# A change to a kernel

A Trainium2 kernel in raw Bass. Each change is traced through the code before it is run; then its result is given, and at the end why.

## The inputs

From the reference program:

~~~python
D_MODEL = 2048
BATCH = 1
SEQ = 256
DEPTH = 2
HEAD_DIM = 128
MIX_WIDTH = 2048
Q_BLOCK = 128
ROPE_THETA = 10000.0
EPS = 1e-6
MASKED = -1e30
FORCED = 1e9
NSA_HEADS = 8
NSA_KV_GROUPS = 2
NSA_CMP_LEN = 32
NSA_CMP_STRIDE = 16
NSA_CMP_HIDDEN = 256
NSA_SEL_LEN = 64
NSA_SEL_TOPN = 16
NSA_WINDOW = 512
DIFF_HEADS = 4
DIFF_QK_DIM = 64
DIFF_V_DIM = 128
DSA_HEADS = 12
DSA_KV_HEADS = 4
IDX_HEADS = 16
IDX_DIM = 64
DSA_TOPK_MAX = 256
MEM_HEADS = 4
MEM_LEN = 256
EVEN_SPLITS = (
    NSA_HEADS * HEAD_DIM,
    6 * NSA_KV_GROUPS * HEAD_DIM,
    NSA_HEADS * 3,
    NSA_HEADS * HEAD_DIM,
    DIFF_HEADS * 2 * DIFF_QK_DIM,
    DIFF_HEADS * 2 * DIFF_QK_DIM,
    DIFF_HEADS * DIFF_V_DIM,
    DIFF_HEADS * DIFF_V_DIM,
    MEM_HEADS * HEAD_DIM,
    MEM_HEADS * HEAD_DIM,
)
EVEN_IN = sum(EVEN_SPLITS)
ODD_IN = sum(ODD_SPLITS)
N_MIXERS = 2
N_ATTN_LAYERS = (DEPTH + N_MIXERS - 1) // N_MIXERS
N_RNN_LAYERS = DEPTH // N_MIXERS
GRID_W = 64
N_KV_HEADS = 4
CONV_W = 4
def setup_inputs(seed=0):
    out = dict(first_inputs(seed))
    for name, value in second_inputs(seed + 1).items():
        if name != "x":
            out[name + "_2"] = value
    return out
def setup_inputs(seed=0):
    import zlib
    import numpy as np
    out = dict(_drawn_inputs(seed))
    spreads = {}
    factors = {'mem_norm_gain': 8.0,
     'mem_qk_gain': 8.0,
     'nsa_qk_gain': 8.0,
     'diff_qk_gain': 4.472,
     'diff_lambda': 5.586,
     'diff_subln_gain': 4.977,
     'dsa_qk_gain': 8.0,
     'norm_mix_2': 3.554,
     'norm_ffn_2': 2.804,
     'attn_q_gain_2': 8.0,
     'attn_k_gain_2': 8.0,
     'rnn_b_a_2': 49.386,
     'rnn_b_i_2': 36.29,
     'rnn_conv_b_2': 3.407}
    for name, (base, spread) in spreads.items():
        noise = np.random.default_rng([zlib.crc32(name.encode()), seed]).standard_normal(out[name].shape)
        drawn = base * np.exp(spread * noise) if base else spread * noise
        out[name] = __import__('jax').numpy.asarray(drawn.astype(out[name].dtype))
    for name, factor in factors.items():
        out[name] = (out[name] * factor).astype(out[name].dtype)
    return out
~~~

## The kernel

This version passes the check below. Parts that the changes do not touch are left out, as marked.

~~~python
import math
from contextlib import ExitStack
import numpy as np
import concourse.bass as bass
import concourse.mybir as mybir
F32 = mybir.dt.float32
F32R = mybir.dt.float32r
BF16 = mybir.dt.bfloat16
ACT = mybir.ActivationFunctionType
ALU = mybir.AluOpType
AX = mybir.AxisListType.X
P = 128
T = 256
MT = T // P
D = 2048
# ... lines 16 to 18 left out
DH = 128
NSA_H, NSA_G = 8, 2
NSA_R = NSA_H // NSA_G
DIFF_H, DIFF_D = 4, 64
MEM_H = 4
DSA_H, DSA_G = 12, 4
# ... lines 25 to 27 left out
CMP_LEN, CMP_STRIDE, CMP_HID = 32, 16, 256
NCMP = (T - CMP_LEN) // CMP_STRIDE + 1
D_FF = 5632
FT = D_FF // P
CHUNK = 512
RAW = 4
GRAN = 2048
HALF = GRAN // 2
HL = 4
RNN_BLOCKS, RNN_W = 8, 256
# ... lines 38 to 43 left out
GROW = dict(mem=0, nsa=512, diff=1024, subln=1152, dsa=1280, aq=1536, ak=1664, lam=1792)
GROWS = 2048
GC_NORM, GC_MEM, GC_MIX, GC_FFN, GC_N = 0, 32, 48, 80, 112
RC_CONVW, RC_CONVB, RC_BA, RC_BI, RC_LAM, RC_N = 0, 64, 80, 112, 144, 176
CT = {}
# ... lines 49 to 52 left out
    CT[_name] = _at
    _at += _n
CT_N = _at
# ... lines 56 to 81 left out
class Signal:
    def __init__(self, ctx, nc, name, step=1):
        self.sem = ctx.enter_context(nc.semaphore(name))
        self.base = 0
        self.step = step
    def at(self, n):
        return (self.base + n) * self.step
    def advance(self, n):
        self.base += n
    def mark(self):
        return Mark(self.sem, self.base, self.step)
class Mark:
    def __init__(self, sem, base, step):
        self.sem, self.base, self.step = sem, base, step
    def at(self, n):
        return (self.base + n) * self.step
class Chain:
    def __init__(self, ctx, nc, name):
        self.sem = ctx.enter_context(nc.semaphore(name))
        self.count = 0
# ... lines 102 to 107 left out
def build(nc, i, out):
    ctx = ExitStack()
    with ctx:
# ... lines 111 to 115 left out
        def take(name, shape, dt=F32, offset=None):
            size = int(np.prod(shape[1:])) * mybir.dt.size(dt) if hasattr(mybir.dt, "size") else int(np.prod(shape[1:])) * (2 if dt == BF16 else 4)
            off = place[0] if offset is None else offset
            t = nc.alloc_sbuf_tensor_at(name, shape, dt, offset=off)
            if offset is None:
                place[0] += (size + 31) // 32 * 32
            return t, off
        e.X, _ = take("resid", [P, MT, D])
        e.AH, a_off = take("act_hi", [P, KT, T], F32R)
        e.AL, _ = take("act_lo", [P, KT, T], F32R)
        e.RAW = [take(f"weights{s}", [P, GRAN])[0] for s in range(RAW)]
# ... lines 127 to 131 left out
        e.PR, p_off = take("proj", [P, MT, EVEN_IN])
        e.KV, _ = take("mem_kv", [P, 2, MT, 1024])
        kv_off = _
        e.CT, _ = take("shape_consts", [P, CT_N])
        e.G, _ = take("gain_rows", [P, GROWS])
        e.GC, _ = take("gain_cols", [P, GC_N])
        e.RC, _ = take("rnn_cols", [P, RC_N])
        e.PET, _ = take("cmp_pos_cols", [P, 64])
        e.W2, _ = take("cmp_w2", [P, 2, 2, DH])
        e.STAT, _ = take("stats", [P, 512])
        e.HSQ, e_off = take("head_squares", [P, MT * CHUNK])
        e.KCT, _ = take("cmp_k_t", [P, 64])
        e.VC, _ = take("cmp_v", [64, DH])
        e.CB, _ = take("causal_bf16", [P, P], BF16)
        e.IB, _ = take("ident_bf16", [P, P], BF16)
        e.NB, nb_off = take("topk_bias_bf16", [P, MT, T], BF16)
        e.LAM, _ = take("lambda", [P, 8])
# ... lines 149 to 156 stand in the diff
        e.QT, _ = take("heads_t", [P, 32, T], F32, a_off)
        e.HT, _ = take("ffn_hidden_t", [P, FT, T], F32, p_off)
        e.GATE, _ = take("ffn_gate", [P, MT, CHUNK], F32, p_off + FT * T * 4)
        e.HID, _ = take("ffn_hidden", [P, MT, CHUNK], F32, p_off + FT * T * 4 + MT * CHUNK * 4)
        e.HH, _ = take("ffn_hidden_hi", [P, 4, T], F32R, a_off)
        e.HLO, _ = take("ffn_hidden_lo", [P, 4, T], F32R, a_off + 4096)
        e.XY, _ = take("rnn_xy", [P, MT, 2 * D], F32, p_off)
        e.XBT, _ = take("rnn_xb_t", [P, KT, T], F32, p_off + 32768)
        e.XC, _ = take("rnn_conv", [P, KT, T], F32, a_off)
        e.HF, _ = take("rnn_forward", [P, KT, T], F32, a_off + 16384)
        e.RA, _ = take("rnn_decay", [P, KT, T], F32, p_off)
        e.RTH = [take(f"rnn_gate{h}", [P, KT, T], F32, off)[0] for h, off in enumerate((w_off, p_off + 16384))]
        e.RIX = [take(f"rnn_input{h}", [P, KT, T], F32, off)[0] for h, off in enumerate((w_off + 16384, p_off + 32768))]
        e.RSQ, _ = take("rnn_decay_squared", [P, 2, 2, T], F32, p_off + 49152)
        e.YBT, _ = take("rnn_gelu_t", [P, KT, T], F32, kv_off)
        e.PS = ctx.enter_context(nc.psum_tensor("psum", [P, 8, 512], F32))
        e.JUNK, _ = take("squares", [P, 1, D], BF16, e_off)
# ... lines 174 to 176 left out
        e.s_used = Signal(ctx, nc, "s_used")
# ... lines 178 to 186 left out
        e.s_turned = Signal(ctx, nc, "s_turned")
        e.s_ahi = Signal(ctx, nc, "s_ahi")
# ... lines 189 to 204 left out
        e.s_setup = Signal(ctx, nc, "s_setup")
# ... lines 206 to 216 left out
        e.s_radicand = Signal(ctx, nc, "s_radicand")
        e.s_rooted = Signal(ctx, nc, "s_rooted")
# ... lines 219 to 235 stand in the diff
        flow = Flow(e)
        flow.add(Gemm, evac="resid", prep=gated)
        flow.add(Gemm, evac="proj", prep=Norm(e, e.X[:], GC_NORM + KT, lead=CHUNK_LEAD), post=odd_heads(e))
        flow.emit()
        gated = odd_mixer(e)
        flow = Flow(e)
        flow.add(Gemm, evac="resid", prep=gated)
        flow.add(Gemm, evac="proj", prep=Norm(e, e.X[:], GC_MIX, lead=CHUNK_LEAD), post=gqa_heads(e))
        flow.emit()
        turned = gqa_mixer(e)
        flow = Flow(e)
        flow.add(Gemm, evac="resid", prep=turned)
        flow.add(FfnUp, prep=Norm(e, e.X[:], GC_FFN, lead=CHUNK_LEAD))
        flow.add(FfnDown)
        flow.add(Gemm, evac="xy", prep=Norm(e, e.X[:], GC_MIX + KT, lead=HALF_LEAD))
        flow.emit()
        rnn_mixer(e)
        flow = Flow(e)
        flow.add(Gemm, evac="resid")
        flow.add(FfnUp, prep=Norm(e, e.X[:], GC_FFN + KT, lead=CHUNK_LEAD))
# ... lines 256 to 266 stand in the diff
    gate, up, down = [], [], []
    for layer in range(2):
        gate.append(dense(i["ffn_w_gate_2"][layer], D_FF))
        up.append(dense(i["ffn_w_up_2"][layer], D_FF))
# ... lines 271 to 277 stand in the diff
    queue += [dense(i["w_out"][0], D), dense(i["odd_w_in"][0], ODD_IN), dense(i["w_out"][1], D)]
    queue += [dense(i["attn_w_qkv_2"][0], 3072), dense(i["attn_w_o_2"][0], D)]
# ... lines 280 to 283 left out
def load(e, sp, g, dst, src, k=None):
    slot = k
    free = (g - RAW + 1) * 2
    if not isinstance(g, int) or free > 0:
        sp.wait_ge(e.s_lo.sem, free)
    sp.dma_start(dst, src).then_inc(e.s_load[slot].sem, 16)
def rnn_granule(e, g8, wa, wi):
    return [w[d, g8].rearrange("(i p) j -> p i j", p=P) for w in (wa, wi) for d in range(2)]
def prefetch(e, sp):
    if not e.queue:
        return
    gm, g0 = e.queue[0], e.gran
    for q in range(4):
        if "rnn" in gm:
            sp.wait_ge(e.s_lo.sem, (g0 + q - RAW + 1) * 2)
            for part, src in enumerate(rnn_granule(e, q, *gm["rnn"])):
# ... lines 300 to 308 stand in the diff
    for s in (e.s_hi, e.s_used, e.s_lo):
        s.advance(2 * n)
# ... lines 311 to 315 left out
class Flow:
    def __init__(self, e):
        self.e, self.stages = e, []
    def add(self, kind, **args):
        prev = self.stages[-1] if self.stages else None
        stage = kind(self.e, prev, **args)
        if prev is not None:
            prev.next = stage
        self.stages.append(stage)
# ... lines 325 to 328 left out
            def _(sp):
                for stage in self.stages:
                    stage.sync(sp)
                prefetch(e, sp)
            @block.scalar
            def _(act):
                for stage in self.stages:
                    stage.scalar(act)
            @block.vector
            def _(dve):
                for stage in self.stages:
                    stage.vector(dve)
            @block.gpsimd
            def _(pool):
                for stage in self.stages:
                    stage.pool(pool)
            @block.tensor
            def _(pe):
                for stage in self.stages:
                    stage.tensor(pe)
class Stage:
    def __init__(self, e, prev, granules, prep=None):
        self.e, self.prev, self.next, self.prep = e, prev, None, prep
        self.g0, self.granules = e.gran, granules
        self.hi, self.lo, self.used = e.s_hi.mark(), e.s_lo.mark(), e.s_used.mark()
        self.load = [s.mark() for s in e.s_load]
        if prep is not None:
            prep.follow(prev)
        end_granules(e, granules)
    def fetched(self, j):
        return self.prev is None and isinstance(j, int) and j < 4
    def split_hi(self, act, j, slot, rounds, n=GRAN):
        e = self.e
        act.wait_ge(self.load[slot].sem, self.load[slot].at(rounds))
        for b in range(2):
            free = self.used.at(j * 2 + b - HL + 1)
            if not isinstance(j, int) or free > 0:
                act.wait_ge(self.used.sem, free)
            e.nc.scalar.activation(e.WH[(2 * slot + b) % HL][:, 0:n // 2], e.RAW[slot][:, b * n // 2:(b + 1) * n // 2],
                                   ACT.Copy).then_inc(self.hi.sem, 1)
    def split_lo(self, dve, j, slot, n=GRAN):
        e = self.e
        for b in range(2):
            s = (2 * slot + b) % HL
# ... lines 373 to 378 stand in the diff
        pass
# ... lines 380 to 393 stand in the diff
        if prep is not None:
            prep.end()
        if post is not None:
            post.end()
    def banks(self, c):
        at = 2 * ((self.first_bank + c) % 2)
        return slice(at, at + 2)
    def ready(self):
        return [(self.evac.sem, self.evac.at(q + 1)) for q in range(4)]
    def sync(self, sp):
# ... lines 404 to 409 stand in the diff
        e, w = self.e, self.widths[c]
        eng.wait_ge(self.used.sem, self.used.at(c * 8 + 8))
        src = e.PS[:, self.banks(c), 0:w]
        if self.kind in ("proj", "xy", "kv"):
# ... lines 414 to 428 stand in the diff
        if self.kind != "resid":
            self.evacuate(act, self.last)
# ... lines 431 to 433 left out
    def scalar(self, act):
        mine = self.kind != "resid"
        prep, post = self.prep, self.post
        for c, w in enumerate(self.widths):
            for q in range(4):
# ... lines 439 to 446 left out
                    prep.after_hi(act, q)
                if c > 0 and post is not None:
# ... lines 449 to 454 stand in the diff
                for q in range(4):
                    post.scalar(act, self.last, q)
    def vector(self, dve):
        mine = self.kind == "resid"
        prep, post = self.prep, self.post
        for c, w in enumerate(self.widths):
            for q in range(4):
# ... lines 462 to 469 left out
                    prep.after_lo(dve, q)
                if post is not None:
# ... lines 472 to 477 stand in the diff
                for q in range(4):
# ... lines 479 to 485 stand in the diff
        e, prep = self.e, self.prep
        if prep is not None:
            prep.before_tensor(pe)
        for c, w in enumerate(self.widths):
            banks = self.banks(c)
# ... lines 491 to 497 stand in the diff
                    wh, wl = (x[(2 * q + b) % HL][:, 0:2 * w].rearrange("p (k n) -> p k n", n=w) for x in (e.WH, e.WL))
# ... lines 499 to 505 left out
                    last.then_inc(self.used.sem, 1)
                if c == 0 and prep is not None:
# ... lines 508 to 565 stand in the diff
                             (GROW["nsa"], DH, DH ** -0.5), (GROW["diff"], DIFF_D, DIFF_D ** -0.5),
                             (GROW["dsa"], DH, DH ** -0.5), (GROW["aq"], DH, DH ** -0.5),
                             (GROW["subln"], DH, 1.0 - LAMBDA_INIT)):
                ch(dve, nc.vector.tensor_scalar(e.G[:, at:at + n], e.G[:, at:at + n], float(f), None, ALU.mult))
# ... lines 570 to 583 stand in the diff
        self.final = prev.ready()
        self.out = e.s_out.mark()
        e.s_out.advance(4)
    def sync(self, sp):
        e = self.e
        dst = e.out[0].rearrange("(m p) d -> p m d", p=P)
        for q in range(4):
            cols = slice(q * CHUNK, (q + 1) * CHUNK)
            sp.wait_ge(*self.final[q])
            sp.dma_start(dst[:, :, cols], e.X[:, :, cols]).then_inc(self.out.sem, 16)
        sp.wait_ge(self.out.sem, self.out.at(4))
    def scalar(self, act):
        self.prev.carry_scalar(act)
    def vector(self, dve):
        self.prev.carry_vector(dve)
# ... lines 599 to 609 stand in the diff
    def __init__(self, e, tile, lead=None):
        self.e, self.tile, self.lead = e, tile, lead
        self.banks = tuple(range(8)) if lead is None else lead.banks
        self.turned, self.ahi, self.alo = e.s_turned.mark(), e.s_ahi.mark(), e.s_alo.mark()
        self.final = None
# ... lines 615 to 619 left out
    def turn(self, pe, q):
# ... lines 621 to 632 left out
    def before_tensor(self, pe):
# ... lines 634 to 647 stand in the diff
            self.turn_hi(act, self.lead.late_halves[q])
    def early_hi(self, act, q):
# ... lines 650 to 656 stand in the diff
            self.turn_lo(dve, self.lead.late_halves[q])
# ... lines 658 to 660 left out
    def pool(self, pool):
        pass
    def turn_hi(self, act, q):
        e = self.e
        for b in (2 * q, 2 * q + 1):
            act.wait_ge(self.turned.sem, self.turned.at(b + 1))
            src = e.PS[:, self.banks[b], :]
# ... lines 668 to 674 left out
    def turn_lo(self, dve, q):
        e = self.e
        for b in (2 * q, 2 * q + 1):
            dve.wait_ge(self.ahi.sem, self.ahi.at(b + 1))
            src = e.PS[:, self.banks[b], :]
# ... lines 680 to 691 left out
class Norm(Turn):
# ... lines 693 to 699 stand in the diff
    def ready(self, pe, k):
        if k % 4 == 0:
            pe.wait_ge(*self.final[k // 4])
    def after_hi(self, act, q):
# ... lines 704 to 710 stand in the diff
                act.wait_ge(self.square.sem, self.square.at(m))
            e.nc.scalar.activation(e.JUNK[:, 0, :], self.src[:, m, :], ACT.Square, accum_out=self.ss[:, m:m + 1]).then_inc(self.square.sem, 1)
# ... lines 713 to 715 left out
    def after_lo(self, dve, q):
        super().after_lo(dve, q)
        e = self.e
        if q == 3:
            dve.wait_ge(self.square.sem, self.square.at(MT))
            e.nc.vector.tensor_scalar(self.ms, self.ss, 1.0 / D, EPS, ALU.mult, ALU.add).then_inc(self.mean.sem, 1)
# ... lines 722 to 727 left out
class Gated(Turn):
    def __init__(self, e, parts):
        tiles = [val + t * P for val, gate, w in parts for t in range(w // P)]
        super().__init__(e, lambda k, m: e.PR[:, m, tiles[k]:tiles[k] + P])
        self.gate, self.pooled = e.s_gate.mark(), e.s_pool.mark()
        self.pieces = [(val + t, gate + t) for val, gate, w in parts for t in range(0, w, CHUNK)]
# ... lines 734 to 739 left out
    def apply(self, eng, piece, signal):
# ... lines 741 to 743 left out
        eng.tensor_tensor(y, y, e.PR[:, :, gate:gate + CHUNK], ALU.mult).then_inc(signal.sem, 1)
    def pool(self, pool):
        self.apply(self.e.nc.gpsimd, len(self.pieces) - 1, self.pooled)
# ... lines 747 to 751 left out
    def end(self):
        super().end()
# ... lines 754 to 773 stand in the diff
            for job in jobs:
# ... lines 775 to 780 left out
    def runs(self, c0, w):
        out, at = [], c0
# ... lines 783 to 796 left out
        at = 64 + (job["index"] % 8 * 3 + kind) * 16
        return self.e.STAT[:, at:at + n]
    def scalar(self, act, c, q):
        e = self.e
        jobs = self.of(c)
        if q == 1 and jobs:
            act.wait_ge(self.evac.sem, self.evac.at(c + 1))
# ... lines 804 to 811 left out
        if q == 3:
            for job in jobs:
                act.wait_ge(self.hmean.sem, self.hmean.at(job["index"] + 1))
                e.nc.scalar.activation(self.stat(job, 1), self.stat(job, 0), ACT.Sqrt).then_inc(self.hroot.sem, 1)
    def vector(self, dve, c, q):
        e = self.e
        ch = e.v_chain
        if q == 0:
            for job in self.of(c - 1):
                h, w = job["v"].shape[2:]
                gain = e.G[:, job["gain"]:job["gain"] + w].unsqueeze(1).unsqueeze(1).to_broadcast([P, MT, h, w])
                e.nc.vector.tensor_tensor(job["v"], job["v"], gain, ALU.mult).then_inc(self.hnorm.sem, 1)
        for job in self.of(c):
# ... lines 825 to 830 left out
            if q == 3:
                dve.wait_ge(self.hroot.sem, self.hroot.at(job["index"] + 1))
# ... lines 833 to 835 left out
    def pool(self, pool):
        e = self.e
        ch = e.p_chain
        mult = lambda out, a, b: e.nc.gpsimd.tensor_tensor(out, a, b, ALU.mult)
        for jobs in self.chunks:
            for job in jobs:
                if job["rot"] is None:
                    continue
                if job["gain"] is None:
                    pool.wait_ge(self.evac.sem, self.evac.at(job["chunk"] + 1))
                else:
                    pool.wait_ge(self.hnorm.sem, self.hnorm.at(job["index"] + 1))
# ... lines 848 to 865 left out
def even_heads(e):
    c = EVEN
    return Heads(e, [(c["q"], NSA_H, DH, GROW["nsa"], ROPE),
                     (c["ks"], NSA_G, DH, GROW["nsa"] + 2 * DH, ROPE),
                     (c["kw"], NSA_G, DH, GROW["nsa"] + 3 * DH, ROPE),
# ... lines 871 to 877 stand in the diff
    c = ODD
    return Heads(e, [(c["iq"], IDX_H, IDX_D, None, ROPE64),
                     (c["ik"], 1, IDX_D, None, ROPE64),
# ... lines 881 to 887 stand in the diff
                 None, 0, [], (GQA_H + 2 * GQA_G) * DH)
# ... lines 889 to 896 left out
        def _(act):
            nc.scalar.activation(sq.rearrange("p (m h d) -> p m h d", m=MT, h=h), v, ACT.Square).then_inc(e.s_square.sem, 1)
            act.wait_ge(e.s_mean.sem, e.s_mean.at(1))
            nc.scalar.activation(root, mean, ACT.Sqrt).then_inc(e.s_root.sem, 1)
# ... lines 901 to 915 left out
def turn_tiles(e, tiles, dst, beside=None):
    nc = e.nc
    shared = 2 if beside is None else 1
    groups = [tiles[j:j + 4] for j in range(0, len(tiles), 4)]
    with nc.Block() as block:
        @block.tensor
        def _(pe):
            for b, group in enumerate(groups):
                if b >= 8:
                    s = (e.s_ahi, e.s_alo)[b % shared]
                    pe.wait_ge(s.sem, s.at((b - 8) // shared + 1))
                for j, t in enumerate(group):
                    last = nc.tensor.transpose(e.PS[:, b % 8, j * P:(j + 1) * P], t, e.CT[:, 0:P])
                last.then_inc(e.s_turned.sem, 1)
        @block.scalar
        def _(act):
            for b in range(0, len(groups), shared):
                act.wait_ge(e.s_turned.sem, e.s_turned.at(b + 1))
                n = len(groups[b]) * P
                nc.scalar.activation(dst[:, b * 512:b * 512 + n], e.PS[:, b % 8, 0:n], ACT.Copy).then_inc(e.s_ahi.sem, 1)
        @block.vector
        def _(dve):
            if beside is not None:
                beside(dve)
            for b in range(1, len(groups) if beside is None else 0, 2):
                dve.wait_ge(e.s_turned.sem, e.s_turned.at(b + 1))
                n = len(groups[b]) * P
                nc.vector.tensor_copy(dst[:, b * 512:b * 512 + n], e.PS[:, b % 8, 0:n]).then_inc(e.s_alo.sem, 1)
# ... lines 944 to 947 left out
def attention(e, steps):
    nc = e.nc
    n = len(steps)
    TURN, VALUES = 2, 4
    BUF = 3
    EBUF = 4
    S = lambda j: e.PS[:, j % BUF, 0:T]
# ... lines 955 to 958 left out
    col = lambda kind, j: e.STAT[:, kind * 64 + j:kind * 64 + j + 1]
# ... lines 960 to 1029 left out
                        dve.wait_ge(e.s_stored.sem, e.s_stored.at(j - s["add"] + 1))
                        ins = nc.vector.scalar_tensor_tensor(s["dst"], O(j), r, s["dst"], ALU.mult, ALU.add)
                    else:
                        ins = nc.vector.tensor_scalar(s["dst"], O(j), r, None, ALU.mult)
# ... lines 1034 to 1042 left out
def causal_steps(e, q, k, v, dst, add, factor, bias=None):
# ... lines 1044 to 1047 left out
        out.append(dict(q=q[:, m * P:(m + 1) * P], k=k[:, 0:nk * P], v=[v[:, t, :] for t in range(nk)], mask=mask,
                        dst=dst[:, m, :], add=MT if add else 0, factor=factor(m)))
# ... lines 1050 to 1053 left out
def heads(view, at, n, w=DH):
    return view[:, :, at:at + n * w].rearrange("p m (h d) -> p m h d", h=n)
# ... lines 1056 to 1058 left out
    kv = e.KV[:, 0]
    compress(e)
    cols = [c["q"] + h * DH for h in range(NSA_H)] + [c["bq"] + h * DH for h in range(DIFF_H)] + \
# ... lines 1062 to 1069 left out
        dst = pr[:, :, c["q"] + h * DH:c["q"] + (h + 1) * DH]
# ... lines 1071 to 1075 left out
        dst = pr[:, :, c["bq"] + h * DH:c["bq"] + (h + 1) * DH]
        for comp in range(2):
            rows = slice(comp * DIFF_D, (comp + 1) * DIFF_D)
            steps += causal_steps(e, e.QT[rows, at_bq + h, :], e.QT[rows, at_bk + h, :], pr[:, :, c["bv"] + h * DH:c["bv"] + (h + 1) * DH],
                                  dst, comp == 1, lambda m, comp=comp: e.LAM[:, 5:6] if comp else None)
# ... lines 1081 to 1089 left out
    gm = e.queue.pop(0)
# ... lines 1091 to 1094 left out
    kc, sq, t = e.SCR[0:64, 2304:2432], e.SCR[0:64, 2432:2560], e.SCR[0:64, 2560:2816]
# ... lines 1096 to 1099 left out
        def _(sp):
            g0 = e.gran
            for q in range(4):
                load(e, sp, g0 + 4 + q, e.RAW[q][:].rearrange("p (k n) -> p k n", n=CMP_HID), gm["second"](0, q), q)
            e.gran += 8
            prefetch(e, sp)
            e.gran -= 8
# ... lines 1107 to 1186 left out
def compressed_attention(e):
    nc = e.nc
    c = EVEN
    S = lambda m: e.PS[:, m, 0:256].rearrange("p (r g c) -> p r g c", r=NSA_R, g=NSA_G)
    EC = lambda m: e.SCR[:, m * 256:(m + 1) * 256]
    used = lambda m: EC(m).rearrange("p (r g c) -> p r g c", r=NSA_R, g=NSA_G)[:, :, :, 0:NCMP]
# ... lines 1193 to 1220 left out
        def _(act):
            for m in range(MT):
                act.wait_ge(e.s_negmax.sem, e.s_negmax.at(m + 1))
                nc.scalar.activation(used(m), used(m), ACT.Exp).then_inc(e.s_exp.sem, 1)
            for m in range(MT):
                act.wait_ge(e.s_pturned.sem, e.s_pturned.at(m + 1))
                nc.scalar.activation(ECT(m), e.PS[0:64, 2 + m, :], ACT.Copy).then_inc(e.s_pcopied.sem, 1)
# ... lines 1228 to 1258 left out
    kv = e.KV[:, 1]
    acc = index_scores(e)
    cols = [c["q"] + h * DH for h in range(DSA_H)] + [c["mq"] + h * DH for h in range(MEM_H)] + [c["k"] + g * DH for g in range(DSA_G)]
# ... lines 1262 to 1281 left out
        def _(dve):
            for a in range(2):
                nc.vector.tensor_copy(twice[:, :, a, :], pr[:, :, c["ik"]:c["ik"] + IDX_D])
            w = pr[:, :, c["iw"]:c["iw"] + IDX_H]
            nc.vector.tensor_scalar(w, w, IDX_H ** -0.5 * IDX_D ** -0.5, None, ALU.mult)
    turn_tiles(e, [pr[:, m, c["iq"] + j * P:c["iq"] + (j + 1) * P] for j in range(8) for m in range(MT)] +
               [twice[:, m].rearrange("p a d -> p (a d)") for m in range(MT)], e.QT[:].rearrange("p a t -> p (a t)"))
# ... lines 1289 to 1497 left out
    def __init__(self, e, prev):
        self.src = e.queue.pop(0)["down"]
        self.n = FT // 4
        super().__init__(e, prev, FT)
        self.evac = e.s_evac.mark()
        e.s_evac.advance(2)
        e.parity = 0
# ... lines 1505 to 1568 left out
    def add(self, dve, h):
        e = self.e
        dve.wait_ge(self.used.sem, self.used.at(2 * FT - 2 + 2 * h))
        for m in range(MT):
            x = e.X[:, m, h * 2 * CHUNK:(h + 1) * 2 * CHUNK]
            b = self.BANK[m][h]
            ins = e.nc.vector.tensor_tensor(x, x, e.PS[:, b:b + 2, :].rearrange("p b n -> p (b n)"), ALU.add)
        ins.then_inc(self.evac.sem, 1)
# ... lines 1577 to 1722 left out
        def _(pool):
            for g, (n, d) in enumerate(groups):
                pool.wait_ge(e.s_sigmoid.sem, e.s_sigmoid.at(2 * g + 2))
                nc.gpsimd.tensor_tensor(mine(e.RIX, g), mine(e.RIX, g), of(e.XC, n), ALU.mult).then_inc(e.s_input.sem, 1)
# ... lines 1727 to 1820 left out
~~~

## The check

Each version is built for the chip and then run in the instruction-level simulator with its race detector on. The run must end, and the outputs must be finite and agree with the reference within bounds. A version can fail by a data race, a semaphore race, a deadlock, NaN or inf, wrong values, a read of memory that it has not written, or a refusal by the build. The simulator fills memory that was never written with NaN and refuses most reads of bytes that still belong to an earlier tile.

## Change 1, to the kernel above

~~~diff
--- before.py
+++ after.py
@@ -149,8 +149,9 @@
         e.RS, _ = take("rstd", [P, MT])
         e.CMB, _ = take("cmp_bias", [P, MT, NCMP])
         e.RP, _ = take("rnn_rates", [P, 6, 32])
-        e.ROT, _ = take("rotation_temps", [P, 2, CHUNK // 2])
+        e.ROT, rot_off = take("rotation_temps", [P, 2, CHUNK // 2])
         assert place[0] <= 229368, place[0]
+        e.ROWS, _ = take("const_rows", [P, 3, P], F32, rot_off)
         e.SCR, _ = take("scratch", [P, 4 * GRAN], F32, w_off)
         e.PROBS, _ = take("probs", [P, 4, T], F32, w_off)
         e.PROBST, _ = take("probs_t", [P, 4, T], F32, w_off + 4 * T * 4)
@@ -219,17 +220,21 @@
         e.s_scanned = Signal(ctx, nc, "s_scanned")
         e.s_summed = Signal(ctx, nc, "s_summed")
         e.s_const = Signal(ctx, nc, "s_const", 16)
-        e.s_mem = Signal(ctx, nc, "s_mem", 16)
-        e.s_x = Signal(ctx, nc, "s_x", 16)
+        e.s_ident = Signal(ctx, nc, "s_ident", 16)
+        e.s_gains = Signal(ctx, nc, "s_gains", 16)
+        e.s_gturned = Signal(ctx, nc, "s_gturned")
+        e.s_gcopied = Signal(ctx, nc, "s_gcopied")
+        e.s_mem = [Signal(ctx, nc, f"s_mem{q}", 16) for q in range(4)]
+        e.s_x = [Signal(ctx, nc, f"s_x{q}", 16) for q in range(4)]
         e.s_rows = Signal(ctx, nc, "s_rows", 16)
         e.s_out = Signal(ctx, nc, "s_out", 16)
         e.v_chain, e.a_chain, e.p_chain = (Chain(ctx, nc, f"s_{n}_chain") for n in ("vector", "scalar", "pool"))
         e.gran = 0
         e.parity = 0
         e.queue = plan(e)
-        load_constants(e)
         flow = Flow(e)
-        flow.add(Gemm, evac="kv", prep=Norm(e, e.PR[:, :, 0:D], GC_MEM, loaded=e.s_mem))
+        flow.add(First)
+        flow.add(Gemm, evac="kv", prep=Norm(e, e.PR[:, :, 0:D], GC_MEM, loaded=e.s_mem, lead=STREAM), beside=Constants(e))
         flow.add(Gemm, evac="proj", prep=Norm(e, e.X[:], GC_NORM, loaded=e.s_x, lead=CHUNK_LEAD), post=even_heads(e))
         flow.emit()
         gated = even_mixer(e)
@@ -256,11 +261,14 @@
         flow.add(FfnDown)
         flow.add(Store)
         flow.emit()
+def even_width(cols):
+    return 2 * -(-cols // (2 * -(-cols // CHUNK)))
 def plan(e):
     i = e.i
     def dense(w, cols):
         v = w.rearrange("(q k p) n -> p q k n", p=P, k=4)
-        return dict(cols=cols, view=lambda c, q, n=CHUNK: v[:, q, :, bass.ds(c * CHUNK, n)])
+        width = even_width(cols)
+        return dict(cols=cols, width=width, view=lambda c, q, n=width: v[:, q, :, bass.ds(c * width, n)])
     def compress(w):
         v = w.rearrange("(q k p) n -> p q k n", p=P, k=8)
         return dict(cols=CMP_HID, view=lambda c, q, n=CMP_HID: v[:, q, :, :])
@@ -271,7 +279,7 @@
         down.append(i["ffn_w_down_2"][layer].rearrange("(k p) n -> p k n", p=P))
     wa, wi = i["rnn_w_a_2"][0], i["rnn_w_i_2"][0]
     kv = i["mem_w_kv"].rearrange("l (q k p) n -> l p q k n", p=P, k=4)
-    queue = [dict(cols=2048, view=lambda c, q, n=CHUNK: kv[c // 2, :, q, :, c % 2 * CHUNK:c % 2 * CHUNK + n])]
+    queue = [dict(cols=2048, width=CHUNK, view=lambda c, q, n=CHUNK: kv[c // 2, :, q, :, c % 2 * CHUNK:c % 2 * CHUNK + n])]
     queue += [dense(i["even_w_in"][0], EVEN_IN)]
     cmp_keys, cmp_values = (compress(i["nsa_cmp_w1"][0, j]) for j in range(2))
     queue += [dict(cmp_keys, second=cmp_values["view"])]
@@ -300,9 +308,9 @@
                 sp.dma_start(e.RAW[q][:, part * 512:(part + 1) * 512].rearrange("p (i j) -> p i j", i=2),
                              src).then_inc(e.s_load[q].sem, 16)
         else:
-            w = min(CHUNK, gm["cols"])
-            src = gm["view"](0, q, w)
-            load(e, sp, g0 + q, e.RAW[q][:].rearrange("p (k n) -> p k n", n=w), src, q)
+            w = min(gm.get("width", CHUNK), gm["cols"])
+            k = GRAN // CMP_HID if w == CMP_HID else 4
+            load(e, sp, g0 + q, e.RAW[q][:, 0:k * w].rearrange("p (k n) -> p k n", n=w), gm["view"](0, q, w), q)
 def arrived(e, eng, slot, rounds):
     eng.wait_ge(e.s_load[slot].sem, e.s_load[slot].at(rounds))
 def end_granules(e, n):
@@ -373,6 +381,9 @@
             dve.wait_ge(self.hi.sem, self.hi.at(j * 2 + b + 1))
             e.nc.vector.tensor_tensor(e.WL[s][:, 0:n // 2], e.RAW[slot][:, b * n // 2:(b + 1) * n // 2],
                                       e.WH[s][:, 0:n // 2].bitcast(F32), ALU.subtract).then_inc(self.lo.sem, 1)
+    banked = True
+    def before_load(self, sp, j):
+        pass
     def pool(self, pool):
         pass
     def carry_scalar(self, act):
@@ -380,14 +391,17 @@
     def carry_vector(self, dve):
         pass
 class Gemm(Stage):
-    def __init__(self, e, prev, evac, prep=None, post=None):
+    def __init__(self, e, prev, evac, prep=None, post=None, beside=None):
         gm = e.queue.pop(0)
+        self.beside = beside
         self.view = gm["view"]
-        self.widths = [min(CHUNK, gm["cols"] - c) for c in range(0, gm["cols"], CHUNK)]
+        self.width = gm["width"]
+        self.widths = [min(self.width, gm["cols"] - c) for c in range(0, gm["cols"], self.width)]
         n = len(self.widths)
         super().__init__(e, prev, 4 * n, prep)
         self.kind, self.post, self.last = evac, post, n - 1
-        self.first_bank = e.parity if prev is not None else 0
+        self.behind = prev is not None and prev.banked
+        self.first_bank = e.parity if self.behind else 0
         e.parity = (self.first_bank + n) % 2
         self.evac = e.s_evac.mark()
         e.s_evac.advance(n)
@@ -404,6 +418,8 @@
         e = self.e
         for c, w in enumerate(self.widths):
             for q in range(4):
+                if self.prev is not None:
+                    self.prev.before_load(sp, 4 * c + q)
                 if not self.fetched(4 * c + q):
                     load(e, sp, self.g0 + 4 * c + q, e.RAW[q][:, 0:4 * w].rearrange("p (k n) -> p k n", n=w), self.view(c, q, w), q)
     def evacuate(self, eng, c):
@@ -414,15 +430,15 @@
             if self.kind == "kv":
                 dst = e.KV[:, c // 2][:, :, c % 2 * CHUNK:c % 2 * CHUNK + w]
             else:
-                dst = dict(proj=e.PR, xy=e.XY)[self.kind][:, :, c * CHUNK:c * CHUNK + w]
+                dst = dict(proj=e.PR, xy=e.XY)[self.kind][:, :, c * self.width:c * self.width + w]
             if self.prep is not None and c == 0:
                 eng.wait_ge(self.prep.scaled.sem, self.prep.scaled.at(1))
-            runs = [(0, w, ACT.Copy)] if self.post is None else self.post.runs(c * CHUNK, w)
+            runs = [(0, w, ACT.Copy)] if self.post is None else self.post.runs(c * self.width, w)
             for lo, hi, func in runs:
                 for m in range(MT):
                     ins = e.nc.scalar.activation(dst[:, m, lo:hi], src[:, m, lo:hi], func, scale=e.RS[:, m:m + 1])
         else:
-            x = e.X[:, :, c * CHUNK:c * CHUNK + w]
+            x = e.X[:, :, c * self.width:c * self.width + w]
             ins = e.nc.vector.tensor_tensor(x, x, src, ALU.add)
         ins.then_inc(self.evac.sem, 1)
     def carry_scalar(self, act):
@@ -449,6 +465,8 @@
                     post.scalar(act, c - 1, q)
                 if c == self.last and self.next is not None:
                     self.next.prep.early_hi(act, q)
+                if self.beside is not None:
+                    self.beside.scalar(act, 4 * c + q)
         if self.next is None:
             self.carry_scalar(act)
             if post is not None:
@@ -472,6 +490,8 @@
                     post.vector(dve, c - 1, q)
                 if c == self.last and self.next is not None:
                     self.next.prep.early_lo(dve, q)
+                if self.beside is not None:
+                    self.beside.vector(dve, 4 * c + q)
         if self.next is None:
             self.carry_vector(dve)
             if post is not None:
@@ -479,7 +499,7 @@
                     post.vector(dve, self.last, q)
                 post.vector(dve, self.last + 1, 0)
     def pool(self, pool):
-        for part in (self.prep, self.post):
+        for part in (self.prep, self.beside, self.post):
             if part is not None:
                 part.pool(pool)
     def tensor(self, pe):
@@ -491,7 +511,7 @@
             for q in range(4):
                 if prep is not None and c == 0:
                     pe.wait_ge(prep.alo.sem, prep.alo.at(2 * q + 2))
-                if q == 0 and (c >= 2 or self.prev is not None):
+                if q == 0 and (c >= 2 or self.behind):
                     pe.wait_ge(self.evac.sem, self.evac.at(c - 1))
                 for b in range(2):
                     pe.wait_ge(self.lo.sem, self.lo.at(c * 8 + q * 2 + b + 1))
@@ -508,58 +528,88 @@
                     prep.after_tensor(pe, q)
                 if c == self.last and self.next is not None:
                     self.next.prep.early_tensor(pe, q)
-def load_constants(e):
-    nc, i = e.nc, e.i
-    rows = e.SCR[:, 0:384].rearrange("p (t n) -> p t n", t=3)
-    flat = lambda a: a.rearrange("(a n) -> a n", a=1) if len(a.shape) == 1 else a.rearrange("(a j) n -> a (j n)", a=1)
-    row_loads = [(GROW["mem"], flat(i["mem_qk_gain"].rearrange("l j n -> (l j) n"))), (GROW["nsa"], flat(i["nsa_qk_gain"][0])),
-                 (GROW["diff"], flat(i["diff_qk_gain"][0])), (GROW["dsa"], flat(i["dsa_qk_gain"][0])), (GROW["subln"], flat(i["diff_subln_gain"][0])),
-                 (GROW["aq"], flat(i["attn_q_gain_2"][0])), (GROW["ak"], flat(i["attn_k_gain_2"][0])), (GROW["lam"], flat(i["diff_lambda"][0]))]
-    with nc.Block() as block:
-        @block.sync
-        def _(sp):
-            sp.dma_start(e.CT[:], i["consts"]).then_inc(e.s_const.sem, 16)
-            sp.dma_start(e.PR[:, :, 0:D], i["mem"][0].rearrange("(m p) d -> p m d", p=P)).then_inc(e.s_mem.sem, 16)
-            for at, name, n in ((GC_NORM, "norm_gain", 32), (GC_MEM, "mem_norm_gain", 16),
-                                (GC_MIX, "norm_mix_2", 32), (GC_FFN, "norm_ffn_2", 32)):
-                src = i[name]
-                src = src.rearrange("(k p) -> k p", p=P) if len(src.shape) == 1 else src.rearrange("l (k p) -> (l k) p", p=P)
-                sp.dma_start(rows[at:at + n, 0, :], src).then_inc(e.s_const.sem, 16)
-            prefetch(e, sp)
-            sp.dma_start(e.X[:], i["x"][0].rearrange("(m p) d -> p m d", p=P)).then_inc(e.s_x.sem, 16)
-        @block.scalar
-        def _(act):
-            for at, name, n in ((RC_CONVW, "rnn_conv_w_2", 64), (RC_CONVB, "rnn_conv_b_2", 16), (RC_BA, "rnn_b_a_2", 32)):
-                src = i[name]
-                src = src.rearrange("a (k p) -> (a k) p", p=P) if len(src.shape) == 2 else src.rearrange("a l (k p) -> (a l k) p", p=P)
-                act.dma_start(rows[at:at + n, 1, :], src).then_inc(e.s_const.sem, 16)
-            for at, name in ((0, "rnn_b_i_2"), (32, "rnn_lambda_2")):
-                act.dma_start(rows[at:at + 32, 2, :], i[name].rearrange("a l (k p) -> (a l k) p", p=P)).then_inc(e.s_const.sem, 16)
-            act.dma_start(rows[64:128, 2, :], i["nsa_cmp_pos"][0].rearrange("j l d -> (j l) d")).then_inc(e.s_const.sem, 16)
-            act.dma_start(e.W2[:], i["nsa_cmp_w2"][0].rearrange("j (i p) d -> p j i d", p=P)).then_inc(e.s_const.sem, 16)
-            act.wait_ge(e.s_turned.sem, e.s_turned.at(1))
-            nc.scalar.activation(e.GC[:], e.PS[:, 0, 0:GC_N], ACT.Copy).then_inc(e.s_ahi.sem, 1)
-            nc.scalar.activation(e.RC[:, 0:112], e.PS[:, 1, 0:112], ACT.Copy).then_inc(e.s_ahi.sem, 1)
-            nc.scalar.activation(e.RC[:, 112:176], e.PS[:, 2, 0:64], ACT.Copy).then_inc(e.s_ahi.sem, 1)
-            nc.scalar.activation(e.PET[:], e.PS[:, 2, 64:128], ACT.Copy).then_inc(e.s_ahi.sem, 1)
+                if self.beside is not None:
+                    self.beside.tensor(pe, 4 * c + q)
+class First(Stage):
+    banked = False
+    def __init__(self, e, prev):
+        super().__init__(e, prev, 0)
+    def sync(self, sp):
+        pass
+    def before_load(self, sp, j):
+        e, i = self.e, self.e.i
+        if j < 4:
+            sp.dma_start(e.PR[:, :, j * CHUNK:(j + 1) * CHUNK],
+                         i["mem"][0].rearrange("(m p) d -> p m d", p=P)[:, :, j * CHUNK:(j + 1) * CHUNK]).then_inc(e.s_mem[j].sem, 16)
+        if j == 5:
+            sp.dma_start(e.CT[:, P:CT_N], i["consts"][:, P:CT_N]).then_inc(e.s_const.sem, 16)
+        if j in (6, 8, 10, 12):
+            q = (j - 6) // 2
+            sp.dma_start(e.X[:, :, q * CHUNK:(q + 1) * CHUNK],
+                         i["x"][0].rearrange("(m p) d -> p m d", p=P)[:, :, q * CHUNK:(q + 1) * CHUNK]).then_inc(e.s_x[q].sem, 16)
+    def scalar(self, act):
+        e, i, nc = self.e, self.e.i, self.e.nc
+        act.dma_start(e.CT[:, 0:P], i["consts"][:, 0:P]).then_inc(e.s_ident.sem, 16)
+        for at, name, n in ((GC_MEM, "mem_norm_gain", 16), (GC_NORM, "norm_gain", 32), (GC_MIX, "norm_mix_2", 32), (GC_FFN, "norm_ffn_2", 32)):
+            src = i[name]
+            src = src.rearrange("(k p) -> k p", p=P) if len(src.shape) == 1 else src.rearrange("l (k p) -> (l k) p", p=P)
+            act.dma_start(e.ROWS[at:at + n, 0, :], src).then_inc(e.s_gains.sem, 16)
+        act.wait_ge(e.s_gturned.sem, e.s_gturned.at(1))
+        nc.scalar.activation(e.GC[:], e.PS[:, 3, 0:GC_N], ACT.Copy).then_inc(e.s_gcopied.sem, 1)
+    def vector(self, dve):
+        dve.wait_ge(self.e.s_gcopied.sem, self.e.s_gcopied.at(1))
+    def tensor(self, pe):
+        e = self.e
+        pe.wait_ge(e.s_ident.sem, e.s_ident.at(1))
+        pe.wait_ge(e.s_gains.sem, e.s_gains.at(4))
+        e.nc.tensor.transpose(e.PS[:, 3, 0:GC_N], e.ROWS[0:GC_N, 0, :], e.CT[0:GC_N, 0:GC_N]).then_inc(e.s_gturned.sem, 1)
+class Constants:
+    TURN, COPY, LAMBDA = 6, 8, 10
+    def __init__(self, e):
+        i = e.i
+        self.e = e
+        flat = lambda a: a.rearrange("(a n) -> a n", a=1) if len(a.shape) == 1 else a.rearrange("(a j) n -> a (j n)", a=1)
+        self.row_loads = [(GROW["mem"], flat(i["mem_qk_gain"].rearrange("l j n -> (l j) n"))), (GROW["nsa"], flat(i["nsa_qk_gain"][0])),
+                          (GROW["diff"], flat(i["diff_qk_gain"][0])), (GROW["dsa"], flat(i["dsa_qk_gain"][0])),
+                          (GROW["subln"], flat(i["diff_subln_gain"][0])), (GROW["aq"], flat(i["attn_q_gain_2"][0])),
+                          (GROW["ak"], flat(i["attn_k_gain_2"][0])), (GROW["lam"], flat(i["diff_lambda"][0]))]
+        self.used = e.s_used.mark()
+        self.col_loads = [(RC_CONVW, 1, "rnn_conv_w_2", 64), (RC_CONVB, 1, "rnn_conv_b_2", 16), (RC_BA, 1, "rnn_b_a_2", 32),
+                          (0, 2, "rnn_b_i_2", 32), (32, 2, "rnn_lambda_2", 32)]
+    def pool(self, pool):
+        e, i = self.e, self.e.i
+        pool.wait_ge(self.used.sem, self.used.at(4))
+        for at, t, name, n in self.col_loads:
+            src = i[name]
+            src = src.rearrange("a (k p) -> (a k) p", p=P) if len(src.shape) == 2 else src.rearrange("a l (k p) -> (a l k) p", p=P)
+            pool.dma_start(e.ROWS[at:at + n, t, :], src).then_inc(e.s_const.sem, 16)
+        pool.dma_start(e.ROWS[64:128, 2, :], i["nsa_cmp_pos"][0].rearrange("j l d -> (j l) d")).then_inc(e.s_const.sem, 16)
+        pool.dma_start(e.W2[:], i["nsa_cmp_w2"][0].rearrange("j (i p) d -> p j i d", p=P)).then_inc(e.s_const.sem, 16)
+        for at, src in self.row_loads:
+            pool.dma_start(e.G[:, at:at + src.shape[1]], src.to_broadcast([P, src.shape[1]])).then_inc(e.s_rows.sem, 16)
+        pool.wait_ge(e.s_const.sem, e.s_const.at(8))
+    def tensor(self, pe, s):
+        e, nc = self.e, self.e.nc
+        if s == self.TURN:
+            pe.wait_ge(e.s_const.sem, e.s_const.at(8))
+            nc.tensor.transpose(e.PS[:, 4, 0:112], e.ROWS[0:112, 1, :], e.CT[0:112, 0:112])
+            nc.tensor.transpose(e.PS[:, 5, 0:128], e.ROWS[:, 2, :], e.CT[:, 0:P]).then_inc(e.s_gturned.sem, 1)
+    def scalar(self, act, s):
+        e, nc = self.e, self.e.nc
+        if s == self.COPY:
+            act.wait_ge(e.s_gturned.sem, e.s_gturned.at(2))
+            nc.scalar.activation(e.RC[:, 0:112], e.PS[:, 4, 0:112], ACT.Copy)
+            nc.scalar.activation(e.RC[:, 112:176], e.PS[:, 5, 0:64], ACT.Copy)
+            nc.scalar.activation(e.PET[:], e.PS[:, 5, 64:128], ACT.Copy).then_inc(e.s_gcopied.sem, 1)
+        if s == self.LAMBDA:
             act.wait_ge(e.s_setup.sem, e.s_setup.at(1))
             nc.scalar.activation(e.LAM[:, 2:4], e.LAM[:, 0:2], ACT.Exp).then_inc(e.s_setup.sem, 1)
-        @block.gpsimd
-        def _(pool):
-            for at, src in row_loads:
-                pool.dma_start(e.G[:, at:at + src.shape[1]], src.to_broadcast([P, src.shape[1]])).then_inc(e.s_rows.sem, 16)
-        n_const, n_rows = 5 + 7, len(row_loads)
-        @block.tensor
-        def _(pe):
-            pe.wait_ge(e.s_const.sem, e.s_const.at(n_const))
-            nc.tensor.transpose(e.PS[:, 0, 0:GC_N], rows[0:GC_N, 0, :], e.CT[0:GC_N, 0:GC_N])
-            nc.tensor.transpose(e.PS[:, 1, 0:112], rows[0:112, 1, :], e.CT[0:112, 0:112])
-            nc.tensor.transpose(e.PS[:, 2, 0:128], rows[:, 2, :], e.CT[:, 0:P]).then_inc(e.s_turned.sem, 1)
-        @block.vector
-        def _(dve):
-            ch = e.v_chain
-            dve.wait_ge(e.s_const.sem, e.s_const.at(n_const))
-            dve.wait_ge(e.s_rows.sem, e.s_rows.at(n_rows))
+    def vector(self, dve, s):
+        e, nc, ch = self.e, self.e.nc, self.e.v_chain
+        if s == self.COPY:
+            dve.wait_ge(e.s_gcopied.sem, e.s_gcopied.at(2))
+            dve.wait_ge(e.s_const.sem, e.s_const.at(8))
+            dve.wait_ge(e.s_rows.sem, e.s_rows.at(len(self.row_loads)))
             ch(dve, nc.vector.tensor_copy(e.CB[:], e.CT[:, CT["causal"]:CT["causal"] + P]))
             ch(dve, nc.vector.tensor_copy(e.IB[:], e.CT[:, 0:P]))
             for at, n, f in ((GROW["mem"], DH, DH ** -0.5), (GROW["mem"] + 2 * DH, DH, DH ** -0.5),
@@ -570,14 +620,10 @@
             lam = e.G[:, GROW["lam"]:GROW["lam"] + 256].rearrange("p (a b d) -> p a b d", a=2, b=2)
             ch(dve, nc.vector.tensor_tensor(e.STAT[:, 0:128].rearrange("p (a d) -> p a d", a=2), lam[:, :, 0, :], lam[:, :, 1, :], ALU.mult))
             nc.vector.tensor_reduce(e.LAM[:, 0:2], e.STAT[:, 0:128].rearrange("p (a d) -> p a d", a=2), AX, ALU.add).then_inc(e.s_setup.sem, 1)
+        if s == self.LAMBDA:
             dve.wait_ge(e.s_setup.sem, e.s_setup.at(2))
             ch(dve, nc.vector.tensor_tensor(e.LAM[:, 4:5], e.LAM[:, 3:4], e.LAM[:, 2:3], ALU.subtract))
             nc.vector.tensor_scalar(e.LAM[:, 5:6], e.LAM[:, 4:5], -LAMBDA_INIT, None, ALU.add)
-    e.s_const.advance(n_const)
-    e.s_rows.advance(n_rows)
-    e.s_turned.advance(1)
-    e.s_ahi.advance(4)
-    e.s_setup.advance(2)
 class Store(Stage):
     def __init__(self, e, prev):
         super().__init__(e, prev, 0)
@@ -599,11 +645,12 @@
     def tensor(self, pe):
         pass
 class Lead:
-    def __init__(self, banks, early_tensor, early_halves, late_tensor, late_halves):
-        self.banks = banks
+    def __init__(self, banks, early_tensor, early_halves, late_tensor, late_halves, at_once=False):
+        self.banks, self.at_once = banks, at_once
         self.early_tensor, self.early_halves = early_tensor, early_halves
         self.late_tensor, self.late_halves = late_tensor, late_halves
 CHUNK_LEAD = Lead((4, 5, 6, 7, 4, 5, 6, 7), {0: 0, 1: 1, 2: 2}, {2: 0, 3: 1}, {1: 3}, {0: 2, 3: 3})
+STREAM = Lead((4, 5, 6, 7, 4, 5, 6, 7), {}, {}, {0: 1, 1: 2, 2: 3}, {}, at_once=True)
 HALF_LEAD = Lead((6, 7, 6, 7, 4, 5, 6, 7), {}, {}, {0: 2, 1: 3}, {0: 0, 1: 1, 2: 2, 3: 3})
 class Turn:
     gain = None
@@ -634,14 +681,16 @@
         if self.lead is None:
             for q in range(4):
                 self.turn(pe, q)
+        elif self.lead.at_once:
+            self.turn(pe, 0)
     def after_tensor(self, pe, q):
         if self.lead is not None and q in self.lead.late_tensor:
             self.turn(pe, self.lead.late_tensor[q])
     def early_tensor(self, pe, q):
-        if q in self.lead.early_tensor:
+        if not self.lead.at_once and q in self.lead.early_tensor:
             self.turn(pe, self.lead.early_tensor[q])
     def before_hi(self, act, q):
-        if self.lead is None:
+        if self.lead is None or self.lead.at_once:
             self.turn_hi(act, q)
     def after_hi(self, act, q):
         if self.lead is not None and q in self.lead.late_halves:
@@ -650,7 +699,7 @@
         if q in self.lead.early_halves:
             self.turn_hi(act, self.lead.early_halves[q])
     def before_lo(self, dve, q):
-        if self.lead is None:
+        if self.lead is None or self.lead.at_once:
             self.turn_lo(dve, q)
     def after_lo(self, dve, q):
         if self.lead is not None and q in self.lead.late_halves:
@@ -693,7 +742,7 @@
     def __init__(self, e, src, gain, loaded=None, lead=None):
         super().__init__(e, lambda k, m: src[:, m, k * P:(k + 1) * P], lead)
         if loaded is not None:
-            self.final = [(loaded.sem, loaded.at(1))] * 4
+            self.final = [(part.sem, part.at(1)) for part in loaded]
         self.src, self.gain = src, gain
         self.square, self.mean, self.root, self.scaled = (s.mark() for s in (e.s_square, e.s_mean, e.s_root, e.s_scaled))
         self.ss, self.ms, self.rt = (e.STAT[:, 2 * j:2 * j + 2] for j in range(3))
@@ -704,7 +753,8 @@
         super().after_hi(act, q)
         e = self.e
         if q == 2:
-            act.wait_ge(*self.final[3])
+            for part in self.final:
+                act.wait_ge(*part)
         if q >= 2:
             m = q - 2
             if m:
@@ -754,20 +804,22 @@
         self.e.s_gate.advance(len(self.pieces) - 1)
         self.e.s_pool.advance(1)
 class Heads:
-    def __init__(self, e, groups, extra, extra_chunk, funcs, cols):
+    def __init__(self, e, groups, extra, extra_at, funcs, cols):
         self.e, self.funcs = e, funcs
         self.evac, self.square, self.hsquare, self.hmean, self.hroot, self.hnorm = (
             s.mark() for s in (e.s_evac, e.s_square, e.s_hsquare, e.s_hmean, e.s_hroot, e.s_hnorm))
-        n = (cols + CHUNK - 1) // CHUNK
-        self.chunks = [[] for _ in range(n)]
+        width = even_width(cols)
+        self.chunks = [[] for _ in range(-(-cols // width))]
         for col, count, w, gain, rot in groups:
             view = heads(e.PR, col, count, w)
-            ends = [(col + (h + 1) * w - 1) // CHUNK for h in range(count)]
+            ends = [(col + (h + 1) * w - 1) // width for h in range(count)]
             for c in sorted(set(ends)):
                 a, b = ends.index(c), ends.index(c) + ends.count(c)
                 self.chunks[c].append(dict(v=view[:, :, a:b, :], gain=gain, rot=rot, chunk=c))
         if extra is not None:
-            self.chunks[extra_chunk].append(dict(v=extra[0], gain=extra[1], rot=None, chunk=extra_chunk))
+            free = extra_at // width
+            assert not any(job["gain"] is not None for job in self.chunks[free])
+            self.chunks[free].append(dict(v=extra[0], gain=extra[1], rot=None, chunk=free))
         self.norms = 0
         for jobs in self.chunks:
             at = 0
@@ -871,7 +923,7 @@
                      (c["bq"], 2 * DIFF_H, DIFF_D, GROW["diff"], ROPE64),
                      (c["bk"], 2 * DIFF_H, DIFF_D, GROW["diff"] + DIFF_D, ROPE64),
                      (c["mq"], MEM_H, DH, GROW["mem"], None)],
-                 (heads(e.KV[:, 0], 0, MEM_H), GROW["mem"] + DH), c["kc"] // CHUNK,
+                 (heads(e.KV[:, 0], 0, MEM_H), GROW["mem"] + DH), c["bv"] + 256,
                  [(c["g"], c["g"] + 3 * NSA_H, ACT.Sigmoid)] +
                  [(c[z], c[z] + w, ACT.Silu) for z, w in (("z", NSA_H * DH), ("bz", DIFF_H * DH), ("mz", MEM_H * DH))], EVEN_IN)
 def odd_heads(e):
@@ -881,7 +933,7 @@
                      (c["q"], DSA_H, DH, GROW["dsa"], ROPE),
                      (c["k"], DSA_G, DH, GROW["dsa"] + DH, ROPE),
                      (c["mq"], MEM_H, DH, GROW["mem"] + 2 * DH, None)],
-                 (heads(e.KV[:, 1], 0, MEM_H), GROW["mem"] + 3 * DH), c["v"] // CHUNK,
+                 (heads(e.KV[:, 1], 0, MEM_H), GROW["mem"] + 3 * DH), c["iq"],
                  [(c[z], c[z] + w, ACT.Silu) for z, w in (("z", DSA_H * DH), ("mz", MEM_H * DH))], ODD_IN)
 def gqa_heads(e):
     return Heads(e, [(0, GQA_H, DH, GROW["aq"], ROPE_AXIAL), (GQA_H * DH, GQA_G, DH, GROW["ak"], ROPE_AXIAL)],
~~~

### Trace

1. The diff, in order.
- `take`: `e.ROWS` ([P,3,P], 1536 bytes) aliases `e.ROT` (2048 bytes).
- Signals: new `s_ident`, `s_gains`, `s_gturned`, `s_gcopied`; `s_mem` and `s_x` become four each; `load_constants` is no longer called; `First` and `Constants` join the first flow.
- `even_width`, `dense`, `prefetch`, `Gemm.width`: chunk widths become equal and even.
- `banked`, `behind`: the evac wait and bank parity are skipped behind `First`.
- `before_load`: mem, CT and x DMAs interleave with the weight loads.
- `beside` hooks appear in scalar, vector, pool and tensor.
- `First` loads the identity and gains, transposes into bank 3 and copies to `GC`.
- `Constants` transposes into banks 4 and 5, fills `RC`, `PET`, `CB`, `IB`, scales `G` and computes `LAM`. The advances of const, rows, turned, ahi and setup go.
- `STREAM`, `at_once`: the kv turns use banks 4 to 7.
- `Norm.final` becomes four waits; `Heads` uses the new width and a new extra chunk.

2. Widths. EVEN_IN = 1024+1536+24+1024+4·512+2·512 = 6680. It takes 14 chunks, and ceil(6680/28) = 239 gives 478. The last chunk is 6680−13·478 = 466, even. A bank holds 512 fp32, so both fit. Widths for 2048, 3072 and 5632 columns stay 512. In `prefetch`, a compress granule has w = 256 and k = 8, which is 2048 columns as before. A head job is placed by its end column: at most 4 ends of 128 or 8 of 64 fall in 478 columns, so 512 square columns per m suffice for chunks of one head width.

3. Does the assert on the extra chunk hold? For even, `bv` = 4632, so (4632+256)//478 = 10. `bk` ends at 4631, chunk 9; the first `mq` head ends at 5783, chunk 12. Chunk 10 has no gained job. For odd, `iq` jobs have gain None, and nothing more is formed here.

4. Weight loads. `fetched` is now False because prev is `First`. `load` for g = 0..3 has free = (g−3)·2 ≤ 0, so no wait; g = 4 waits for lo 2. `First` advances by 0 granules. SP issues mem q before weight q, CT at j = 5, and X at j = 6, 8, 10, 12. Each mem and X part has its own semaphore, used at 1, and nothing shares a partial count.

5. Counts. `s_const`: one on SP, five column loads, `nsa_cmp_pos` and `W2` give 8; every wait is `at(8)`. `s_gains` gets 4, waited at 4. `s_rows` gets 8, waited at 8. Nothing waits on a partial count of a shared DMA semaphore. The `s_setup` advance is gone; any other users of `s_setup` would lie in lines left out, and no printed line outside this code waits on it.

6. Can the hooks deadlock? PE turns q = 0, then waits alo 2 and multiplies. It turns q = 1 after q = 0, q = 2 after q = 1, q = 3 after q = 2. ACT and DVE handle the halves of q just as their loop reaches q. The reuse of banks 4,5 by turn 2 follows PE's own wait for alo 2, and banks 6,7 by turn 3 follow alo 4. PE at s = 6 waits for `s_const`: Pool issues after used 4, already produced by s = 1, and SP reaches j = 5 after lo 2. ACT at s = 8 needs gturned 2 from s = 6; DVE at s = 8 needs gcopied 2. At s = 10 ACT needs setup 1 from DVE's s = 8, and DVE needs setup 2 from ACT's s = 10. No cycle.

7. Does bank 3 collide? The gain transpose writes it and ACT reads it. Gemm c = 1 writes banks 2 and 3 with no evac wait, since `behind` is False. PE does wait for `self.lo`, incremented by DVE after `dve.wait_ge(self.e.s_gcopied.sem, self.e.s_gcopied.at(1))`. That orders the ACT read before the matmul.

8. Banks 4 and 5 at s = 6 follow alo 6, awaited at c = 0, q = 2. Their next writer is the early turn at s = 12. There PE has waited for lo of c = 3, which DVE issues after its gcopied 2 wait at s = 8. The three copies complete in order on ACT's strict FIFO and the last one increments. Closed.

9. `ROWS` over `ROT`: the rotation temporaries are written by Pool after an evac of the proj Gemm, and ACT reaches that evac after waiting gturned 2. The transposes have read `ROWS` by then. `STAT[:, 0:128]` is written by DVE at s = 8. The next Norm's squares on ACT come after its `s_setup.at(1)` wait, which fires after the reduce that reads `STAT`.

10. The identity: `turn` reads `CT[:, 0:P]` on PE, which waited `s_ident` in `First.tensor`. The gain transpose reads rows 0..111 of `ROWS`, and the four loads cover 32+16+32+32 = 112.

11. Who orders `GC` before its readers? The writer is ACT: `nc.scalar.activation(e.GC[:], e.PS[:, 3, 0:GC_N], ACT.Copy).then_inc(e.s_gcopied.sem, 1)`. DVE waits for it. ACT also reads gains in `turn_hi`. The body lines 668 to 674 are left out, but AH is the high part of the turned, gained activation and `s_ahi` is awaited by DVE before the low part. The printed `split_hi` does not scale the weights and evac scales only by `e.RS`, so the per-column gain has to enter at ACT's high part.

12. What does ACT wait for between that write and `turn_hi(0)`? Only `self.turned.at(1)`, and perhaps a load. PE raises turned in `before_tensor` after `s_ident`, `s_gains` and mem 0. PE waits on no gcopied or lo before turn 0. The split's used wait for j = 0 has free = 0−3 and 1−3, so none. The left-out lines are unchanged and cannot name the new `s_gcopied`. So no chain runs from completion of the `GC` write to ACT's read of it as a per-partition scale.

13. Is ACT's own program order enough? The Trainium skill on VectorE states that the same-engine read-after-write is not safe, and names a ScalarE output used as the next op's `scale` operand as read stale. The kernel treats it so: `Heads.scalar` has ACT wait for `self.evac`, which ACT itself raised, and `Norm.after_hi` waits for `self.square.at(m)` between two ACT writes of JUNK. Before the change, the `GC` copy sat in its own Block, ended before the Gemm flow. That separation is now removed and nothing replaces it on ACT.

14. Weighing. Counts, banks, widths and waits across engines close. What remains is the ACT write of `GC` followed by ACT's scale read in `turn_hi(0)`, met at the first granule on every schedule. The forecast is a data race report on `gain_cols`. The remaining doubt is the unseen body of `turn_hi` and how strictly the detector treats this pair.

Verdict before the run: it fails with a data race (chance of passing: 23 in 100).

### Result

The version failed with a data race.

~~~text
RaceCondition: Single-core race (core 0)
READ(gain_cols_68) without proper synchronization with prior op WRITE(gain_cols_68) which is Activation instruction #6, but this READ is only synchronized with Activation instructions through #0.
Prior Instruction I-274 : ACT Activation wait:S[s_gturned]>=1 out=[dt.float32@gain_cols_68_set:[[112, 128], [1, 112]]] in=[dt.float32@psum_set+1536:[[4096, 128], [1, 112]], 0, 1, 0] func=ActivationFunctionType.Copy  update:S[s_gcopied]++1
Current Instruction I-276 : ACT Activation wait:S[s_turned]>=1 out=[dt.float32r@act_hi_50_set:[[4096, 128], [1, 256]]] in=[dt.float32@psum_set+2048:[[4096, 128], [1, 256]], 0, dt.float32@gain_cols_68_set+32:[[112, 128], [1, 1]], 0] func=ActivationFunctionType.Copy 
~~~

## Trying a fix

Step 12, with step 13, already found this fault. I-274 is the `GC` copy that raises `s_gcopied`; I-276 reads `gain_cols` at +32, column `GC_MEM`, as its scale while waiting only for `s_turned`>=1. ACT must wait for its own completed copy; `First.scalar` serves every later gain read.

~~~diff
--- before.py
+++ after.py
@@ -557,4 +557,5 @@
         act.wait_ge(e.s_gturned.sem, e.s_gturned.at(1))
         nc.scalar.activation(e.GC[:], e.PS[:, 3, 0:GC_N], ACT.Copy).then_inc(e.s_gcopied.sem, 1)
+        act.wait_ge(e.s_gcopied.sem, e.s_gcopied.at(1))
     def vector(self, dve):
         dve.wait_ge(self.e.s_gcopied.sem, self.e.s_gcopied.at(1))
~~~

The wait sits between the copy and every ACT read of `GC`, and the copy itself supplies the count, so no deadlock arises. The second `s_gcopied` increment follows this wait on ACT, so it cannot stand in for the first. `RC` and `PET` have no printed reader in this flow. What remains is a fault hidden behind the first one: the dropped `s_setup` advance, or the new chunk widths in left-out lines of `Heads`. Chance of passing: 77 in 100.

The patched version stopped with an error in the simulator.

~~~text
RuntimeError: Attempt to update semaphore #150 s_const in software dma but it must start at 0 and instead its value is 16
~~~

### A second try, on top of the first

The race message on `gain_cols` is gone; the first try stands, and a second fault that it hid now shows. `First.before_load` issues the `CT` load from SP at j == 5 on `s_const`, which leaves it at 16. `Constants.pool` then issues its seven loads from Pool, which are software DMAs, on the same semaphore, and the simulator demands that it start at 0 there. Before the change SP and ACT fed `s_const`, and Pool used only `s_rows`; moving the column loads to Pool set this off. The repair has to give the SP load its own semaphore and leave `s_const` to Pool's five columns, `nsa_cmp_pos` and `W2`, so its waits become 7. Pool and DVE also read the tables and get the new wait. PE's transposes need only the identity. `s_rows` has Pool loads alone, `s_ident` and `s_gains` ACT loads alone.

~~~diff
--- before.py
+++ after.py
@@ -222,4 +222,5 @@
         e.s_const = Signal(ctx, nc, "s_const", 16)
         e.s_ident = Signal(ctx, nc, "s_ident", 16)
+        e.s_tables = Signal(ctx, nc, "s_tables", 16)
         e.s_gains = Signal(ctx, nc, "s_gains", 16)
         e.s_gturned = Signal(ctx, nc, "s_gturned")
@@ -543,5 +544,5 @@
                          i["mem"][0].rearrange("(m p) d -> p m d", p=P)[:, :, j * CHUNK:(j + 1) * CHUNK]).then_inc(e.s_mem[j].sem, 16)
         if j == 5:
-            sp.dma_start(e.CT[:, P:CT_N], i["consts"][:, P:CT_N]).then_inc(e.s_const.sem, 16)
+            sp.dma_start(e.CT[:, P:CT_N], i["consts"][:, P:CT_N]).then_inc(e.s_tables.sem, 16)
         if j in (6, 8, 10, 12):
             q = (j - 6) // 2
@@ -589,9 +590,10 @@
         for at, src in self.row_loads:
             pool.dma_start(e.G[:, at:at + src.shape[1]], src.to_broadcast([P, src.shape[1]])).then_inc(e.s_rows.sem, 16)
-        pool.wait_ge(e.s_const.sem, e.s_const.at(8))
+        pool.wait_ge(e.s_const.sem, e.s_const.at(7))
+        pool.wait_ge(e.s_tables.sem, e.s_tables.at(1))
     def tensor(self, pe, s):
         e, nc = self.e, self.e.nc
         if s == self.TURN:
-            pe.wait_ge(e.s_const.sem, e.s_const.at(8))
+            pe.wait_ge(e.s_const.sem, e.s_const.at(7))
             nc.tensor.transpose(e.PS[:, 4, 0:112], e.ROWS[0:112, 1, :], e.CT[0:112, 0:112])
             nc.tensor.transpose(e.PS[:, 5, 0:128], e.ROWS[:, 2, :], e.CT[:, 0:P]).then_inc(e.s_gturned.sem, 1)
@@ -610,5 +612,6 @@
         if s == self.COPY:
             dve.wait_ge(e.s_gcopied.sem, e.s_gcopied.at(2))
-            dve.wait_ge(e.s_const.sem, e.s_const.at(8))
+            dve.wait_ge(e.s_const.sem, e.s_const.at(7))
+            dve.wait_ge(e.s_tables.sem, e.s_tables.at(1))
             dve.wait_ge(e.s_rows.sem, e.s_rows.at(len(self.row_loads)))
             ch(dve, nc.vector.tensor_copy(e.CB[:], e.CT[:, CT["causal"]:CT["causal"] + P]))
~~~

`s_const` now starts at 0 for Pool and reaches exactly seven loads, and no wait for eight is left. SP issues the table load at j == 5 without depending on Pool, so the added waits close no cycle. One more semaphore is taken, well inside 256 by the number #150. The remaining risk is a fault further on that the stop hid, in left-out lines that rely on the old `s_setup` base or on the chunk widths. Chance of passing: 79 in 100.

The patched version passed the check.

The second run confirms both mends together, on this schedule; the patched version was not run on a chip. The patch cures both faults and keeps the change. ACT gives up going on before its `GC` copy completes. The second cause says "Pool and DVE also read the tables": for DVE `e.CT[:, CT["causal"]:CT["causal"] + P]` shows it, for Pool it is a guess at left-out lines.

## Why change 1 failed

The rule of the first fault comes from its message: a read has to be ordered after the write's completion on the same engine too, for example by a wait on it or by a chain of waits through other engines. Before the change the copy stood in a separate Block that ended before the Gemm flow. The added wait is a real order, since the increment fires when the copy completes. Harm on a chip is unclear: the Trainium skill on VectorE measured stale reads for a ScalarE accumulator output used as the next `scale`, not for a plain output with a PE wait between. Not run there.

The rule of the second fault also comes from a message: a semaphore that software DMAs, those issued from Pool, increment has to be 0 at the first of them. The Trainium skill on DMA likewise asks for a dedicated semaphore that is 0 at first DMA use. `load_constants` kept to this by giving the Pool loads `s_rows`.

The trace in hindsight. The forecast was right. Steps 11 to 13 decided it. Step 11 inferred the gain read from left-out lines, and the message confirms it.

Step 13 is false in "names a ScalarE output used as the next op's `scale` operand": the measured case is a ScalarE accumulator output, while `GC` is a plain output. The conclusion stands by the message.

The trace missed the second fault. Step 5 counts the 8 increments of `s_const` rightly and notes that one comes from SP, but does not ask whether an SP load and the Pool loads may share a semaphore. So "Counts, banks, widths and waits across engines close" in step 14 left a failure that the race hid.

Recounting 478 and 466, the `s_const` total of 8, the 112 rows and the free values −3 and −2 finds no error. The result settles the doubt about how strict the detector is on this pair. Step 3 left the odd extra chunk open; the build reached the simulator, so its assert held. Step 5 also left other users of `s_setup` open; the patched version passed without the old advance.

To carry over. When setup code moves from its own Block into the stream of a stage, check for each buffer that an engine both writes and reads there that the read is ordered after the write's completion, by the engine's own wait or an explicit drain, or by a wait on something that another engine raises after it waited for that completion. A wait by another engine that leads to no wait before the read does not count. When a DMA moves to another issuing engine, check also which engines feed its semaphore, not only the total.
